# A change to a kernel

A Trainium2 kernel in Tile. Each change is traced through the code before it is run; then its result is given, and at the end why.

## The inputs

From the reference program:

~~~python
D_MODEL = 1024
BATCH = 1
SEQ = 512
DEPTH = 1
HEAD_DIM = 64
V_DIM = 2 * HEAD_DIM
N_HEADS = D_MODEL // V_DIM
D_QK = 2 * N_HEADS * HEAD_DIM
D_V = N_HEADS * V_DIM
D_CONV = D_MODEL
CONV_WIDTH = 31
D_FF = 4 * D_MODEL
N_BRANCH = 2
N_MOD = 6
ROPE_THETA = 10000.0
Q_BLOCK = 128
EPS = 1e-6
D_IN = 2 * D_CONV + 2 * D_QK + D_V + N_BRANCH * D_MODEL
kernel_name = "hybrid_conformer_diffattn_block"
_first_inputs = setup_inputs
_narrow_inputs = setup_inputs
~~~

The reference program's inputs, by name, type and shape:

~~~text
x: float32 [1, 512, 1024]
c: float32 [1, 1024]
w_ada: float32 [1, 1024, 6144]
b_ada: float32 [1, 6144]
pre_norm1: float32 [1, 1024]
post_norm1: float32 [1, 1024]
w_in: float32 [1, 1024, 7168]
conv_w: float32 [1, 31, 1024]
conv_b: float32 [1, 1024]
conv_ln_g: float32 [1, 1024]
conv_ln_b: float32 [1, 1024]
conv_w_out: float32 [1, 1024, 1024]
conv_b_out: float32 [1, 1024]
lambda_q1: float32 [1, 64]
lambda_k1: float32 [1, 64]
lambda_q2: float32 [1, 64]
lambda_k2: float32 [1, 64]
head_norm: float32 [1, 128]
w_o: float32 [1, 1024, 1024]
pre_norm2: float32 [1, 1024]
post_norm2: float32 [1, 1024]
w_ff1: float32 [1, 1024, 4096]
w_ff2: float32 [1, 4096, 1024]
~~~

## The kernel

This version passes the check below.

~~~python
from contextlib import ExitStack
import numpy as np
import concourse.bass as bass
import concourse.tile as tile
from concourse import mybir
from concourse.masks import make_causal_mask, make_identity
from concourse._compat import with_exitstack
F32 = mybir.dt.float32
F32R = mybir.dt.float32r
BF16 = mybir.dt.bfloat16
AF = mybir.ActivationFunctionType
ALU = mybir.AluOpType
AX = mybir.AxisListType
P = 128
D = 1024
T = 512
KT = D // P
NTB = T // P
NH = 8
HD = 64
CW = 31
PAD = CW - 1
UW = 544
DFF = 4 * D
EPS = 1e-6
LAM_INIT = 0.2
NEG = -1e30
CFG = {'raw': 3, 'hi': 3, 'lo': 3, 'ahead': 1, 'araw': 1, 'qk': 10, 'vb': 3, 'plane': 5, 'dma_u': 3, 'dma_g': 1, 'dma_r': 3, 'dma_c': 0, 'dma_o': 0, 'dma_f1': 0, 'dma_f2': 0, 'dma_first': 1, 'r_u': 0.7, 'r_g': 0.65, 'r_p': 0.5, 'r_c1': 0.45, 'r_c': 0.4, 'd1': 2.0, 'd2': 0.8, 'd3': 0.8, 'evac': 200, 'mod_pe': ((0, 0), (0, 1)), 'wa': 6, 'f_dve': 1, 'wn': 1, 'tail': 2, 'co_att': 7, 'nsplit': 2, 'lag': 8, 'rope_dma': 1, 'ada_dma': 0, 'r_a': 0.15, 'rb': 1, 'tail0': 0, 'sc_dve': 1, 'deep': 1, 'alb': 2, 'h2_act': 0, 'fpre': 2, 'mod_wait': 1, 'pin_mod': 0, 'pin_aT': 0, 'pin_oT': 0, 'ada_rl': 0, 'av_copy': 1, 'nfore': 2, 'kfore': 4, 'wo_at': 5}
def r32(ap):
    return ap.bitcast(F32R)
def halves(n=2):
    return [slice(i * T, (i + 1) * T) for i in range(n)]
@with_exitstack
def block_kernel(ctx, tc, io, out):
    nc = tc.nc
    w_in, w_ada = io["w_in"][0], io["w_ada"][0]
    w_co, w_o, w_ff1, w_ff2 = io["conv_w_out"][0], io["w_o"][0], io["w_ff1"][0], io["w_ff2"][0]
    x_src = io["x"][0].rearrange("(b p) d -> b p d", p=P)
    out_v = out[0].rearrange("(b p) d -> b p d", p=P)
    const = ctx.enter_context(tc.tile_pool(name="const", bufs=1))
    planes = ctx.enter_context(tc.tile_pool(name="planes", bufs=1))
    wp = ctx.enter_context(tc.tile_pool(name="wp", bufs=1))
    tmp = ctx.enter_context(tc.tile_pool(name="tmp", bufs=1))
    ps = ctx.enter_context(tc.tile_pool(name="ps", bufs=1, space=bass.MemoryType.PSUM))
    def plane(name):
        return tmp.tile([P, T], F32, tag="plane", name=name, bufs=CFG["plane"])
    def small(name, n):
        return tmp.tile([P, n], F32, tag="small", name=name, bufs=16)
    def ps_proj(name):
        return ps.tile([P, T], F32, tag="pj", name=name, bufs=2)
    def ps_wide(name):
        return ps.tile([P, 2, T], F32, tag="s", name=name, bufs=2)
    def ps_t(name):
        return ps.tile([P, T], F32, tag="t", name=name)
    def ps_o(name):
        return ps.tile([P, T], F32, tag="o", name=name)
    p0_stack = ExitStack()
    p0 = p0_stack.enter_context(tc.tile_pool(name="p0", bufs=1))
    pa = p0.tile([P, P], F32, name="pa")
    pb = p0.tile([P, P], F32, name="pb")
    pc = p0.tile([8, P], F32, name="pc")
    nc.sync.dma_start(pc, io["c"].rearrange("o (r c) -> (o r) c", c=P))
    nc.scalar.dma_start(pa[0:48], io["b_ada"].rearrange("o (r c) -> (o r) c", c=P))
    nc.scalar.dma_start(pa[48:56], io["pre_norm1"].rearrange("o (r c) -> (o r) c", c=P))
    x_sb = p0.tile([P, NTB, D], F32, name="x_sb")
    ident = const.tile([P, P], F32, name="ident")
    make_identity(nc, ident)
    cs = const.tile([P, KT], F32, name="cs")
    pt = ps_t("c_t")
    nc.tensor.transpose(pt[:, 0:8], pc, ident[0:8, 0:8])
    silu = nc.scalar.activation(cs, pt[:, 0:8], AF.Silu)
    def load_wa(k0, n):
        was = []
        for base in (D, 0):
            wa = p0.tile([P, KT, CFG["wn"] * P], F32, tag="wa", name="wa", bufs=CFG["wa"])
            c0 = base + k0 * P
            nc.sync.dma_start(wa[:, :, 0:n], w_ada[:, c0:c0 + n].rearrange("(k p) c -> p k c", p=P))
            was.append(wa)
        return was
    wa_first = load_wa(0, P)
    for tb in range(NTB):
        nc.sync.dma_start(x_sb[:, tb], x_src[tb])
    one = const.tile([P, 1], F32, name="one")
    nc.vector.memset(one, 1.0)
    onesd = const.tile([P, P], F32, name="onesd")
    nc.vector.memset(onesd, 1.0 / D)
    mhalf = const.tile([P, 4], F32, name="mhalf")
    nc.vector.memset(mhalf, -0.5)
    mone = const.tile([P, 1], F32, name="mone")
    nc.vector.memset(mone, -1.0)
    epsc = const.tile([P, 1], F32, name="epsc")
    nc.vector.memset(epsc, EPS)
    identr = const.tile([P, P], F32, name="identr")
    maskr = const.tile([P, P], F32, name="maskr")
    pac = const.tile([P, 56], F32, name="pac")
    pbc = const.tile([P, 57], F32, name="pbc")
    bada1 = const.tile([P, 48], F32, name="bada1")
    cw = const.tile([P, KT, CW], F32, name="cw")
    s1, sh1, s2, sh2, g1, g2 = (const.tile([P, KT], F32, name=n) for n in ("s1", "sh1", "s2", "sh2", "g1", "g2"))
    hnc = const.tile([P, 1], F32, name="hnc")
    neglam = const.tile([P, 1], F32, name="neglam")
    bada = pac[:, 0:48]
    pre1 = pac[:, 48:56]
    conv_b, ln_g, ln_b, b_out, pre2, post1, post2 = (pbc[:, 8 * i:8 * i + 8] for i in range(7))
    def group(slot, name, width=T):
        w = UW if slot == "U" else T
        pairs = [None] * (KT // 2)
        def at(ct, sl=slice(0, width)):
            i = ct // 2
            if pairs[i] is None:
                pairs[i] = planes.tile([P, 2, w], F32, tag=f"{slot}{i}", name=f"{name}{i}")
            return pairs[i][:, ct % 2, sl]
        def pair(i):
            at(2 * i)
            return pairs[i]
        at.pair = pair
        return at
    U, ACC, GC, GA = group("U", "u", PAD + T), group("ACC", "acc"), group("GC", "gc"), group("GA", "ga")
    HH, HL = group("HH", "hh"), group("HL", "hl")
    def rstd_of(dst, ms):
        nc.gpsimd.tensor_scalar(ms[:, 0:1], ms[:, 0:1], ms[:, 1:2] if ms.shape[1] == 2 else 0.0, EPS, ALU.add, ALU.add)
        nc.gpsimd.tensor_tensor(dst, ms[:, 0:1], mhalf[:, 0:1], ALU.pow)
    nsplit = {}
    def sub_w(hi, lo, raw, kind):
        nc.scalar.copy(r32(hi), raw)
        n = nsplit[kind] = nsplit.get(kind, 0) + 1
        every = CFG.get("dma_" + kind, 0)
        if kind == "first" and n <= CFG["f_dve"]:
            every = 0
        if every == 1 or (every > 1 and n % every):
            nc.scalar.activation(r32(lo), raw, AF.Copy, scale=-1.0)
            nc.gpsimd.dma_start(r32(lo), raw, accum_op=ALU.add)
        else:
            vec.tensor_tensor(r32(lo), raw, hi, ALU.subtract)
    def raw_tile(shape, name):
        return wp.tile(shape, F32, tag="raw", name=f"raw_{name}", bufs=CFG["raw"])
    def split_w(raw, shape, name, kind):
        hi = wp.tile(shape, F32, tag="hi", name=f"hi_{name}", bufs=CFG["hi"])
        lo = wp.tile(shape, F32, tag="lo", name=f"lo_{name}", bufs=CFG["lo"])
        sub_w(hi, lo, raw, kind)
        return hi, lo
    def w_cols(w, col, name, kind):
        raw = raw_tile([P, KT, P], name)
        nc.sync.dma_start(raw, w[:, col:col + P].rearrange("(k p) c -> p k c", p=P))
        return split_w(raw, [P, KT, P], name, kind)
    def w_v(g, kk):
        raw = raw_tile([P, 4, 2 * P], "v")
        c0 = 4 * D + 2 * g * P
        nc.sync.dma_start(raw, w_in[kk * T:(kk + 1) * T, c0:c0 + 2 * P].rearrange("(k p) c -> p k c", p=P))
        return split_w(raw, [P, 4, 2 * P], "v", "r")
    def w_rows(w, k, name, kind):
        raw = raw_tile([P, D], name)
        nc.sync.dma_start(raw, w[k * P:(k + 1) * P])
        return split_w(raw, [P, D], name, kind)
    w_specs, w_ready = [], []
    def next_w():
        while w_specs and len(w_ready) <= CFG["ahead"]:
            fn, *args = w_specs.pop(0)
            w_ready.append(fn(*args))
        return w_ready.pop(0)
    plog = []
    def mm3(o, sh, sl, mh, ml, first, last):
        nc.tensor.matmul(o, r32(sh), r32(mh), start=first, stop=False)
        nc.tensor.matmul(o, r32(sh), r32(ml), start=False, stop=False)
        plog[:] = [nc.tensor.matmul(o, r32(sl), r32(mh), start=False, stop=last)]
    vlog = []
    class Front:
        def __getattr__(self, name):
            op = getattr(nc.vector, name)
            def call(*args, **kw):
                ins = op(*args, **kw)
                vlog.append(ins.ins if hasattr(ins, "ins") else ins)
                return ins
            return call
    class Beside:
        def __getattr__(self, name):
            op = getattr(nc.vector, name)
            def call(*args, **kw):
                lag = CFG["lag"]
                if lag < 0 or len(vlog) <= lag:
                    return op(*args, **kw)
                with tc.issue_after(vlog[-1 - lag]):
                    return op(*args, **kw)
            return call
    vec, bgv = Front(), Beside()
    def ins_of(ins):
        return ins.ins if hasattr(ins, "ins") else ins
    def behind(on=True):
        return tc.issue_after(ins_of(plog[-1])) if on and plog else ExitStack()
    clk = dict(t=0.0, bg=0.0, ada=0.0, rate=0.0, resume=0.0)
    att_q, bg_q, ada_q = [], [], []
    def tick(dt):
        clk["t"] += dt
        clk["bg"] += dt * clk["rate"]
        while bg_q and clk["bg"] >= 1.0:
            clk["bg"] -= 1.0
            if next(bg_q[0], "end") == "end":
                bg_q.pop(0)
        clk["ada"] += dt * CFG["r_a"]
        while ada_q and clk["ada"] >= 1.0:
            clk["ada"] -= 1.0
            if next(ada_q[0], "end") == "end":
                ada_q.pop(0)
        while att_q and clk["t"] >= clk["resume"]:
            d = next(att_q[0], None)
            if d is None:
                att_q.pop(0)
            else:
                clk["resume"] = clk["t"] + d
    def drain_att():
        while att_q:
            if next(att_q[0], None) is None:
                att_q.pop(0)
    def drain_bg(left=0):
        while ada_q and not left:
            if next(ada_q[0], "end") == "end":
                ada_q.pop(0)
        while len(bg_q) > left:
            if next(bg_q[0], "end") == "end":
                bg_q.pop(0)
    def proj(mh, ml, o):
        hi, lo = next_w()
        for k in range(KT):
            mm3(o, hi[:, k], lo[:, k], mh(k), ml(k), k == 0, k == KT - 1)
            tick(0.65)
    nfirst = 3
    for ct in range(nfirst, KT):
        w_specs += [(w_cols, w_in, ct * P, "ua", "u"), (w_cols, w_in, D + ct * P, "ub", "u")]
    for ct in range(KT):
        w_specs.append((w_cols, w_in, 6 * D + ct * P, "gate", "g"))
    for g in range(NH // 2):
        for c0 in (2 * D, 3 * D, 2 * D + T, 3 * D + T):
            w_specs.append((w_cols, w_in, c0 + g * P, "qk", "r"))
        w_specs += [(w_v, g, 0), (w_v, g, 1)]
    conv_gates = (4, 5, 6, 7, 0, 1, 2, 3)
    for ct in conv_gates:
        w_specs.append((w_cols, w_in, 5 * D + ct * P, "gate", "g"))
    for ct in range(KT):
        w_specs.append((w_cols, w_co, ct * P, "co", "c"))
    cwr = p0.tile([CW, D], F32, name="cwr")
    lamv = p0.tile([P, 4, HD], F32, name="lamv")
    pt = ps_t("pa_t")
    nc.tensor.transpose(pt[:, 0:56], pa[0:56], ident[0:56, 0:56])
    nc.vector.tensor_copy(pac, pt[:, 0:56])
    nc.vector.tensor_scalar(bada1, bada, 1.0, None, ALU.add)
    ssx = small("ssx", NTB)
    rsx = small("rsx", NTB)
    for tb in range(NTB):
        junk = p0.tile([P, D], BF16, tag="junk", name="junk")
        with tc.issue_after(silu.ins if hasattr(silu, "ins") else silu):
            nc.scalar.activation(junk, x_sb[:, tb], AF.Square, scale=D ** -0.5, accum_out=ssx[:, tb:tb + 1])
        rstd_of(rsx[:, tb:tb + 1], ssx[:, tb:tb + 1])
        nc.vector.tensor_scalar(x_sb[:, tb], x_sb[:, tb], rsx[:, tb:tb + 1], None, ALU.mult)
    grp_s = [ps_wide("g0"), ps_wide("g1")]
    grp = [ps_proj("g2"), ps_proj("g3"), grp_s[0][:, 0], grp_s[0][:, 1], grp_s[1][:, 0], grp_s[1][:, 1]]
    def first_chunk(k):
        raw = raw_tile([P, 2, nfirst * P], "f")
        rows = w_in[k * P:(k + 1) * P]
        nc.sync.dma_start(raw[:, 0], rows[:, 0:nfirst * P])
        nc.sync.dma_start(raw[:, 1], rows[:, D:D + nfirst * P])
        return split_w(raw, [P, 2, nfirst * P], "f", "first")
    for k0, nk in (((0, 1), (1, 1), (2, 2), (4, 2), (6, 2)) if CFG["wn"] == 2 else [(k, 1) for k in range(KT)]):
        n = nk * P
        was = load_wa(k0, n) if k0 else wa_first
        firsts = [first_chunk(k0 + j) for j in range(nk)]
        on_pe = [(k0, i) in CFG["mod_pe"] for i in range(2)]
        accs = [None if on_pe[i] else p0.tile([P, CFG["wn"] * P], F32, tag="acc", name="acc", bufs=4) for i in range(2)]
        for q in range(KT):
            for wa, acc in zip(was, accs):
                if acc is None:
                    continue
                if q == 0:
                    nc.vector.tensor_scalar(acc[:, 0:n], wa[:, 0, 0:n], cs[:, 0:1], None, ALU.mult)
                else:
                    nc.vector.scalar_tensor_tensor(acc[:, 0:n], wa[:, q, 0:n], cs[:, q:q + 1], acc[:, 0:n], ALU.mult, ALU.add)
        for j in range(nk):
            k = k0 + j
            po = ps_o("mod")
            js = slice(j * P, (j + 1) * P)
            for i in range(2):
                if on_pe[i]:
                    for q in range(KT):
                        nc.tensor.matmul(po[:, i:i + 1], was[i][:, q, js], cs[:, q:q + 1], start=q == 0, stop=q == KT - 1)
                else:
                    nc.tensor.matmul(po[:, i:i + 1], accs[i][:, js], one, start=True, stop=True)
            nc.vector.scalar_tensor_tensor(s1[:, k:k + 1], po[:, 0:1], bada1[:, 8 + k:9 + k], pre1[:, k:k + 1], ALU.add, ALU.mult)
            nc.vector.tensor_scalar(sh1[:, k:k + 1], po[:, 1:2], bada[:, k:k + 1], None, ALU.add)
            pt = ps_t("xT")
            for tb in range(NTB):
                nc.tensor.transpose(pt[:, tb * P:(tb + 1) * P], x_sb[:, tb, k * P:(k + 1) * P], ident)
            h = plane("h")
            nc.scalar.activation(r32(HH(k)), pt, AF.Identity, bias=sh1[:, k:k + 1], scale=s1[:, k:k + 1])
            nc.scalar.activation(h, pt, AF.Identity, bias=sh1[:, k:k + 1], scale=s1[:, k:k + 1])
            nc.vector.tensor_tensor(r32(HL(k)), h, HH(k), ALU.subtract)
            hi, lo = firsts[j]
            for i in range(2 * nfirst):
                sl = (slice(None), i % 2, slice((i // 2) * P, (i // 2 + 1) * P))
                mm3(grp[i], hi[sl], lo[sl], HH(k), HL(k), k == 0, k == KT - 1)
    for i, n in enumerate(("conv_b", "conv_ln_g", "conv_ln_b", "conv_b_out", "pre_norm2", "post_norm1", "post_norm2")):
        nc.sync.dma_start(pb[8 * i:8 * i + 8], io[n].rearrange("o (r c) -> (o r) c", c=P))
    nc.sync.dma_start(pb[56:57], io["head_norm"])
    nc.sync.dma_start(cwr, io["conv_w"][0])
    for i, n in enumerate(("lambda_q1", "lambda_q2", "lambda_k1", "lambda_k2")):
        nc.sync.dma_start(lamv[:, i], io[n][0].partition_broadcast(P))
    maskf = p0.tile([P, P], F32, name="maskf")
    make_causal_mask(nc, maskf, NEG)
    nc.vector.tensor_copy(r32(maskr), maskf)
    nc.vector.tensor_copy(r32(identr), ident)
    pt = ps_t("pb_t")
    nc.tensor.transpose(pt[:, 0:57], pb[0:57], ident[0:57, 0:57])
    nc.vector.tensor_copy(pbc, pt[:, 0:57])
    nc.vector.tensor_scalar(hnc, pbc[:, 56:57], (1.0 - LAM_INIT) * float(P) ** 0.5, None, ALU.mult)
    po = ps_o("cw_t")
    for ct in range(KT):
        nc.tensor.transpose(po[:, ct * CW:(ct + 1) * CW], cwr[:, ct * P:(ct + 1) * P], ident[0:CW, 0:CW])
    nc.vector.tensor_copy(cw, po[:, 0:KT * CW].rearrange("p (k c) -> p k c", c=CW))
    for i in range(KT // 2):
        nc.gpsimd.memset(U.pair(i)[:, :, 0:PAD], 0.0)
    lprod = p0.tile([P, 2, HD], F32, name="lprod")
    lsum = small("lsum", 2)
    nc.vector.tensor_tensor(lprod, lamv[:, 0:2], lamv[:, 2:4], ALU.mult)
    nc.vector.tensor_reduce(lsum, lprod, AX.X, ALU.add)
    lexp = small("lexp", 2)
    nc.scalar.activation(lexp, lsum, AF.Exp)
    nc.vector.tensor_tensor(neglam, lexp[:, 1:2], lexp[:, 0:1], ALU.subtract)
    nc.vector.tensor_scalar(neglam, neglam, -LAM_INIT, None, ALU.add)
    p0_stack.close()
    att_stack = ExitStack()
    ap_ = att_stack.enter_context(tc.tile_pool(name="att", bufs=1))
    cosT = ap_.tile([P, T], F32, name="cosT")
    sinT = ap_.tile([P, T], F32, name="sinT")
    nc.sync.dma_start(cosT, io["cos"])
    nc.sync.dma_start(sinT, io["sin"])
    u_done = [False] * KT
    def conv_steps():
        for c0 in range(0, KT, 2):
            for j in range(CW):
                for ct in (c0, c0 + 1):
                    while not u_done[ct]:
                        yield
                    src = U(ct, slice(j, j + T))
                    wcol = cw[:, ct, j:j + 1]
                    if j == 0:
                        nc.scalar.activation(ACC(ct), src, AF.Identity, bias=conv_b[:, ct:ct + 1], scale=wcol)
                    else:
                        bgv.scalar_tensor_tensor(ACC(ct), src, wcol, ACC(ct), ALU.mult, ALU.add)
                yield
    CH, CL = group("U", "ch"), group("ACC", "cl")
    def conv_norm():
        tot = plane("tot")
        bgv.tensor_tensor(tot, ACC(0), ACC(1), ALU.add)
        for ct in range(2, KT):
            bgv.tensor_tensor(tot, tot, ACC(ct), ALU.add)
            if ct % 2:
                yield
        mean = ap_.tile([P, T], F32, tag="rl", name="mean")
        pm = ps_t("mean")
        nc.tensor.matmul(pm, onesd, tot, start=True, stop=True)
        nc.scalar.copy(mean, pm)
        yield
        sqs = plane("sqs")
        for ct in range(KT):
            bgv.tensor_tensor(ACC(ct), ACC(ct), mean, ALU.subtract)
            if ct == 0:
                nc.scalar.activation(sqs, ACC(ct), AF.Square)
            else:
                sq = plane("sq")
                nc.scalar.activation(sq, ACC(ct), AF.Square)
                bgv.tensor_tensor(sqs, sqs, sq, ALU.add)
            yield
        pv = ps_t("var")
        nc.tensor.matmul(pv, onesd, sqs, start=True, stop=True)
        rl = ap_.tile([P, T], F32, tag="rl", name="rl")
        nc.scalar.activation(rl, pv, AF.Sqrt, bias=epsc)
        for i in range(4):
            bgv.reciprocal(rl[:, i * P:(i + 1) * P], rl[:, i * P:(i + 1) * P])
        yield
        for c0 in range(0, KT, 2):
            zs = [plane("z"), plane("z")]
            for ct, z in zip((c0, c0 + 1), zs):
                bgv.tensor_tensor(z, ACC(ct), rl, ALU.mult)
                nc.scalar.activation(z, z, AF.Silu, bias=ln_b[:, ct:ct + 1], scale=ln_g[:, ct:ct + 1])
            for ct, z in zip((c0, c0 + 1), zs):
                nc.scalar.copy(r32(CH(ct)), z)
                bgv.tensor_tensor(r32(CL(ct)), z, CH(ct), ALU.subtract)
            yield
    def ada_cols(base, half, dst):
        col = base * D + half * T
        if CFG["ada_dma"]:
            acc = wp.tile([P, T], F32, tag="ada", name="ada")
            for q in range(KT):
                raw = acc if q == 0 else wp.tile([P, T], F32, tag="araw", name="raw_a", bufs=CFG["araw"])
                nc.sync.dma_start(raw, w_ada[q * P:(q + 1) * P, col:col + T])
                nc.scalar.activation(raw, raw, AF.Copy, scale=cs[:, q:q + 1])
                if q:
                    nc.gpsimd.dma_start(acc, raw, accum_op=ALU.add)
                yield
        else:
            acc = plane("ada") if base == 5 or not CFG["ada_rl"] else ap_.tile([P, T], F32, tag="rl", name="ada")
            for q in range(0, KT, 2):
                raw = wp.tile([P, 2, T], F32, tag="araw", name="raw_a", bufs=CFG["araw"])
                nc.sync.dma_start(raw, w_ada[q * P:(q + 2) * P, col:col + T].rearrange("(k p) c -> p k c", p=P))
                for i in range(2):
                    if q + i == 0:
                        bgv.tensor_scalar(acc, raw[:, 0], cs[:, 0:1], None, ALU.mult)
                    else:
                        bgv.scalar_tensor_tensor(acc, raw[:, i], cs[:, q + i:q + i + 1], acc, ALU.mult, ALU.add)
                yield
        for _ in range(CFG["mod_wait"]):
            yield
        with behind(CFG["pin_mod"]):
            po = ps_t("modc")
            for i in range(4):
                nc.tensor.transpose(po[:, i * P:(i + 1) * P], acc[:, i * P:(i + 1) * P], ident)
        sl = slice(half * 4, half * 4 + 4)
        b = bada[:, base * 8 + half * 4:base * 8 + half * 4 + 4]
        bgv.tensor_reduce(dst[:, sl], po.rearrange("p (k c) -> p k c", c=P), AX.X, ALU.add)
        bgv.tensor_tensor(dst[:, sl], dst[:, sl], b, ALU.add)
    def modulations():
        for base, dst in ((4, s2), (3, sh2), (2, g1)):
            for half in range(2):
                yield from ada_cols(base, half, dst)
        bgv.scalar_tensor_tensor(s2, s2, 1.0, pre2, ALU.add, ALU.mult)
        bgv.tensor_tensor(g1, g1, post1, ALU.mult)
    def gate_mod():
        for half in range(2):
            yield from ada_cols(5, half, g2)
        bgv.tensor_tensor(g2, g2, post2, ALU.mult)
    def gate_rows(cols, slot):
        rows = post.tile([P, 2, T], F32, tag=slot, name=f"rows_{slot}")
        for half in range(2):
            dg = plane("diag")
            for i in range(4):
                ct = half * 4 + i
                vec.tensor_scalar(dg[:, i * P:(i + 1) * P], ident, cols[:, ct:ct + 1], float(D), ALU.mult, ALU.mult)
            po = ps_t("rows")
            nc.tensor.matmul(po, onesd, dg, start=True, stop=True)
            nc.scalar.copy(rows[:, half], po)
        return rows
    bg_q += [conv_steps(), conv_norm()]
    ada_q.append(modulations())
    def glu(ct, pa_, pb_):
        sg = plane("sg")
        with tc.high_priority(offset=CFG["evac"]):
            nc.scalar.activation(sg, pb_, AF.Sigmoid)
            vec.tensor_tensor(U(ct, slice(PAD, PAD + T)), pa_, sg, ALU.mult)
        u_done[ct] = True
    for ct in range(nfirst):
        glu(ct, grp[2 * ct], grp[2 * ct + 1])
    clk["rate"] = CFG["r_u"]
    for ct in range(nfirst, KT):
        o = ps_wide("uab")
        proj(HH, HL, o[:, 0])
        proj(HH, HL, o[:, 1])
        glu(ct, o[:, 0], o[:, 1])
    def gate(dst, ct):
        o = ps_proj("gate")
        proj(HH, HL, o)
        with tc.high_priority(offset=CFG["evac"]):
            nc.scalar.activation(dst(ct), o, AF.Sigmoid)
    def rope_a(is_q, name):
        o = ps_proj(name)
        proj(HH, HL, o)
        f, sw = plane("qf"), plane("qs")
        with tc.high_priority(offset=CFG["evac"]):
            evac = nc.scalar.activation(f, o, AF.Copy, scale=HD ** -0.5 if is_q else 1.0)
        vec.tensor_tensor(sw, f, sinT, ALU.mult)
        vec.tensor_tensor(f, f, cosT, ALU.mult)
        for b in range(4):
            s = (b ^ 1) * 32
            nc.gpsimd.dma_start(f[b * 32:(b + 1) * 32], sw[s:s + 32], accum_op=ALU.add)
        return is_q, name, f, evac
    def rope_b(g, part, after):
        is_q, name, f, _ = part
        def qk(n):
            return ap_.tile([P, T], F32, tag="qk", name=f"{name}_{n}", bufs=CFG["qk"])
        A, B = slice(0, HD), slice(HD, P)
        hi, lo = plane(f"{name}hi"), plane(f"{name}lo")
        with tc.issue_after(after) if CFG["rb"] else ExitStack():
            nc.scalar.copy(r32(hi), f)
        vec.tensor_tensor(r32(lo), f, hi, ALU.subtract)
        t0, t1 = qk("t0"), qk("t1")
        if is_q:
            for t, half in ((t0, A), (t1, B)):
                nc.scalar.dma_start(t[A], hi[half])
            for t, half in ((t0, A), (t1, B)):
                nc.sync.dma_start(t[B], lo[half])
            return t0, t1
        i = 2 * (1 - g % 2) + int(name[1]) - 1
        kl = planes.tile([P, 2, T], F32, tag=f"GC{i}", name=f"kl{i}")
        for t, half in ((t0, A), (t1, B)):
            for rows in (A, B):
                nc.scalar.dma_start(t[rows], hi[half])
        for j, half in enumerate((A, B)):
            for rows in (A, B):
                nc.sync.dma_start(kl[rows, j], lo[half])
        return t0, t1, kl
    def v_tiles(g, between):
        hl = [next_w(), next_w()]
        vts = [ap_.tile([P, NTB, 2 * P], F32, tag="v", name="vt", bufs=CFG["vb"]) for j in range(2)]
        for b0 in (0, 2):
            o = ps_proj("v")
            for i in range(2):
                sl = slice((b0 + i) * P, (b0 + i + 1) * P)
                for k in range(KT):
                    hi, lo = hl[k // 4]
                    mm3(o[:, i * 2 * P:(i + 1) * 2 * P], HH(k, sl), HL(k, sl), hi[:, k % 4], lo[:, k % 4], k == 0, k == KT - 1)
                    tick(0.33)
            ov = o.rearrange("p (b j c) -> p b j c", j=2, c=P)
            for j in range(2):
                vh, vl = vts[j][:, b0:b0 + 2, 0:P], vts[j][:, b0:b0 + 2, P:]
                with tc.high_priority(offset=CFG["evac"]):
                    evac = nc.scalar.copy(r32(vh), ov[:, :, j])
                    vec.tensor_tensor(r32(vl), ov[:, :, j], vh, ALU.subtract)
            if b0 == 0:
                last = between(ins_of(evac))
        return vts, last
    tails = []
    def heads(g, q, kk, vts):
        units = [(j, qb) for j in range(2) for qb in range(NTB)]
        probs, acc = {}, {}
        def scores(j, qb):
            n = (qb + 1) * P
            qs = slice(qb * P, n)
            if qb == 0:
                acc[j] = [small("l", 2 * NTB), None]
            lsm = acc[j][0]
            s = ps_wide("s")
            for b in range(2):
                qt, kt, kl = q[b][j], kk[b][j], kk[b][2]
                o = s[:, b, 0:n]
                nc.tensor.matmul(o, r32(qt[:, qs]), r32(kt[:, 0:n]), start=True, stop=False)
                nc.tensor.matmul(o, r32(qt[:, qs]), r32(kl[:, j, 0:n]), start=False, stop=False)
                nc.tensor.matmul(s[:, b, qs], r32(identr), r32(maskr), start=False, stop=True)
            nm = small("nm", 2)
            vec.tensor_reduce(nm, s[:, :, 0:n], AX.X, ALU.max, negate=True)
            p = [ap_.tile([P, T], F32, tag=f"p{b}", name=f"p{b}", bufs=2 - b) for b in range(2)]
            for b in (1, 0):
                nc.scalar.activation(p[b][:, 0:n], s[:, b, 0:n], AF.Exp, bias=nm[:, b:b + 1],
                                     accum_out=lsm[:, b * NTB + qb:b * NTB + qb + 1])
            f, r1 = small("f", 1), small("r1", 1)
            nc.gpsimd.tensor_tensor(r1, lsm[:, NTB + qb:NTB + qb + 1], mone, ALU.pow)
            vec.scalar_tensor_tensor(f, lsm[:, qb:qb + 1], neglam, r1, ALU.mult, ALU.mult)
            vec.scalar_tensor_tensor(p[0][:, 0:n], p[1][:, 0:n], f, p[0][:, 0:n], ALU.mult, ALU.add)
            probs[j, qb] = p[0]
        def turn(j, qb):
            n = (qb + 1) * P
            a = probs[j, qb]
            pt = ps_t("aT")
            with behind(CFG["pin_aT"]):
                for kb in range(qb + 1):
                    ks = slice(kb * P, (kb + 1) * P)
                    nc.tensor.transpose(pt[:, ks], a[:, ks], ident)
            ah = ap_.tile([P, T], F32, tag="ah", name="ah", bufs=2)
            al = ap_.tile([P, T], F32, tag="al", name="al", bufs=CFG["alb"])
            nc.scalar.copy(r32(ah[:, 0:n]), pt[:, 0:n])
            vec.tensor_tensor(r32(al[:, 0:n]), pt[:, 0:n], ah[:, 0:n], ALU.subtract)
            probs[j, qb] = ah, al
        def weigh(j, qb):
            if qb == 0:
                acc[j][1] = ps_o("av")
            po = acc[j][1]
            ah, al = probs.pop((j, qb))
            v = vts[j]
            o = po[:, qb % 2 * 2 * P:(qb % 2 + 1) * 2 * P]
            for kb in range(qb + 1):
                ks = slice(kb * P, (kb + 1) * P)
                nc.tensor.matmul(o, r32(ah[:, ks]), r32(v[:, kb]), start=kb == 0, stop=False)
            for kb in range(qb + 1):
                ks = slice(kb * P, (kb + 1) * P)
                nc.tensor.matmul(o[:, 0:P], r32(al[:, ks]), r32(v[:, kb, 0:P]), start=False, stop=kb == qb)
        def out_part(j, qb):
            po = acc[j][1]
            if qb == 0:
                acc[j] += [ap_.tile([P, T], F32, tag="on", name="on", bufs=2), small("ss", NTB)]
            on, ss = acc[j][2:]
            if qb % 2 == 0:
                return
            o2 = on[:, (qb - 1) * P:(qb + 1) * P].rearrange("p (b c) -> p b c", c=P)
            p2 = po.rearrange("p (b h c) -> p b h c", b=2, c=P)
            nc.scalar.copy(o2, p2[:, :, 1])
            vec.tensor_tensor(o2, p2[:, :, 0], o2, ALU.add)
            for b in (qb - 1, qb):
                junk = ap_.tile([P, P], BF16, tag="junk", name="junk3")
                nc.scalar.activation(junk, on[:, b * P:(b + 1) * P], AF.Square, accum_out=ss[:, b:b + 1])
        def norm(j):
            lsm, po, on, ss = acc[j]
            l2 = small("l2", NTB)
            vec.tensor_tensor(l2, lsm[:, 0:NTB], lsm[:, 0:NTB], ALU.mult)
            vec.scalar_tensor_tensor(l2, l2, P * EPS, ss, ALU.mult, ALU.add)
            rs = small("rs", NTB)
            nc.gpsimd.tensor_tensor(rs, l2, mhalf, ALU.pow)
            tails.append((2 * g + j, on, rs))
        def scale_out():
            h, on, rs = tails[0]
            v = on.rearrange("p (b c) -> p b c", c=P)
            vec.tensor_tensor(v, v, rs.unsqueeze(2).broadcast_to([P, NTB, P]), ALU.mult)
        def turn_back():
            h, on, rs = tails.pop(0)
            pt = ps_t("oT")
            with behind(CFG["pin_oT"]):
                for qb in range(NTB):
                    qs = slice(qb * P, (qb + 1) * P)
                    nc.tensor.transpose(pt[:, qs], on[:, qs], ident)
            vec.scalar_tensor_tensor(GA(h), pt, hnc, GA(h), ALU.mult, ALU.mult)
        nu, deep = len(units), CFG["deep"]
        scores(*units[0])
        yield CFG["d2"]
        for i in range(nu + deep):
            if i + 1 < nu:
                scores(*units[i + 1])
                yield CFG["d1"]
            if i < nu:
                turn(*units[i])
                yield CFG["d2"]
            if i < deep:
                continue
            u = units[i - deep]
            weigh(*u)
            out_part(*u)
            if u[1] == NTB - 1:
                norm(u[0])
            elif tails and u[1] == min(CFG["tail0"], CFG["tail"]):
                scale_out()
            if tails and u[1] == CFG["tail"]:
                turn_back()
            yield CFG["d3"]
        if g == NH // 2 - 1:
            scale_out()
            yield CFG["d1"]
            turn_back()
    clk["rate"] = CFG["r_g"]
    for ct in range(KT):
        gate(GA, ct)
    for g in range(NH // 2):
        clk["rate"] = CFG["r_p"]
        qk, part = [], None
        for is_q, name in ((True, "q1"), (False, "k1"), (True, "q2"), (False, "k2")):
            nxt = rope_a(is_q, name)
            if part:
                qk.append(rope_b(g, part, ins_of(nxt[3])))
            part = nxt
        vts, k2 = v_tiles(g, lambda after: rope_b(g, part, after))
        q1, k1, q2 = qk
        drain_att()
        att_q.append(heads(g, (q1, q2), (k1, k2), vts))
    clk["rate"] = CFG["r_c1"]
    for ct in conv_gates:
        gate(GC, ct)
    drain_bg()
    clk["rate"] = CFG["r_c"]
    YH, YL = group("GC", "yh"), group("GA", "yl")
    post = None
    WOH, WOL = [], []
    def load_wo():
        k = len(WOH)
        pool, th, tl = (planes, f"HH{k}", f"HL{k}") if k < 4 else (post, f"a{k - 4}", f"b{k - 4}")
        WOH.append(pool.tile([P, D], F32, tag=th, name="woh"))
        WOL.append(pool.tile([P, D], F32, tag=tl, name="wol"))
        raw = raw_tile([P, D], "wo")
        nc.sync.dma_start(raw, w_o[k * P:(k + 1) * P])
        sub_w(WOH[k], WOL[k], raw, "o")
    def merge(i):
        ys = []
        for ct in (2 * i, 2 * i + 1):
            ys.append(plane("y"))
            vec.tensor_tensor(ys[-1], GC(ct), GA(ct), ALU.add)
        for ct, y in zip((2 * i, 2 * i + 1), ys):
            nc.scalar.copy(r32(YH(ct)), y)
            vec.tensor_tensor(r32(YL(ct)), y, YH(ct), ALU.subtract)
    def end_attention():
        drain_att()
        drain_bg()
        att_stack.close()
        return ctx.enter_context(tc.tile_pool(name="post", bufs=1))
    for ct in range(KT):
        if ct == CFG["co_att"]:
            post = end_attention()
        o = ps_proj("yc")
        proj(CH, CL, o)
        with tc.high_priority(offset=CFG["evac"]):
            vec.scalar_tensor_tensor(GC(ct), o, b_out[:, ct:ct + 1], GC(ct), ALU.add, ALU.mult)
        if ct % 2 and ct < KT - 1:
            merge(ct // 2)
        if CFG["wo_at"] <= ct < CFG["wo_at"] + 4:
            load_wo()
    if post is None:
        post = end_attention()
    merge(KT // 2 - 1)
    while len(WOH) < KT:
        load_wo()
    x2 = [post.tile([P, 2, T], F32, tag=f"x{tb}", name=f"x2{tb}") for tb in range(NTB)]
    def X(i):
        return x2[i // 2][:, i % 2]
    for tb in range(NTB):
        nc.sync.dma_start(x2[tb].rearrange("p h c -> p (h c)"), x_src[tb])
    G1 = gate_rows(g1, "g1r")
    for c in range(DFF // P):
        w_specs.append((w_cols, w_ff1, c * P, "ff1", "f1"))
    nkf = DFF // P
    nend = 8
    for c in range(nkf - nend):
        w_specs.append((w_rows, w_ff2, c, "ff2", "f2"))
    def residual(tb, hv, gr):
        ss = small("ss2", 2)
        ts = []
        for i in range(2):
            junk = plane("junk2")
            nc.scalar.activation(junk, hv[i], AF.Square, scale=D ** -0.5, accum_out=ss[:, i:i + 1])
            t = plane("t")
            vec.tensor_tensor(t, hv[i], gr[:, i], ALU.mult)
            ts.append(t)
        rs = small("rs2", 1)
        rstd_of(rs, ss)
        for i in range(2):
            xs = X(2 * tb + i)
            vec.scalar_tensor_tensor(xs, ts[i], rs, xs, ALU.mult, ALU.add)
    H2H, H2L = group("U", "h2h"), group("ACC", "h2l")
    def second_norm(tb):
        ss = small("ss3", 2)
        for i in range(2):
            junk = plane("junk3")
            nc.scalar.activation(junk, X(2 * tb + i), AF.Square, scale=D ** -0.5, accum_out=ss[:, i:i + 1])
        rs = small("rs3", 1)
        rstd_of(rs, ss)
        tsl = slice(tb * P, (tb + 1) * P)
        for i in range(2):
            xn = plane("xn")
            vec.tensor_scalar(xn, X(2 * tb + i), rs, None, ALU.mult)
            pt = ps_t("x2T") if i == 0 else ps_o("x2T")
            h = plane("h2")
            for q in range(4):
                qs = slice(q * P, (q + 1) * P)
                nc.tensor.transpose(pt[:, qs], xn[:, qs], ident)
            for q in range(4):
                ct = 4 * i + q
                qs = slice(q * P, (q + 1) * P)
                if i == CFG["h2_act"]:
                    nc.scalar.activation(h[:, qs], pt[:, qs], AF.Identity, bias=sh2[:, ct:ct + 1], scale=s2[:, ct:ct + 1])
                else:
                    vec.tensor_scalar(h[:, qs], pt[:, qs], s2[:, ct:ct + 1], sh2[:, ct:ct + 1], ALU.mult, ALU.add)
            for q in range(2):
                pi = 2 * i + q
                src = h[:, 2 * q * P:2 * (q + 1) * P].rearrange("p (q c) -> p q c", c=P)
                nc.scalar.copy(r32(H2H.pair(pi)[:, :, tsl]), src)
                vec.tensor_tensor(r32(H2L.pair(pi)[:, :, tsl]), src, H2H.pair(pi)[:, :, tsl], ALU.subtract)
    def y_part(o, tb, k0, k1):
        tsl = slice(tb * P, (tb + 1) * P)
        for half, hs in enumerate(halves()):
            for k in range(k0, k1):
                mm3(o[:, half], YH(k, tsl), YL(k, tsl), WOH[k][:, hs], WOL[k][:, hs], k == 0, k == KT - 1)
    nfore = CFG["nfore"]
    os_ = [ps_wide("y") for _ in range(nfore)]
    for tb in range(nfore):
        y_part(os_[tb], tb, 0, CFG["kfore"])
    for tb in range(NTB):
        if tb < nfore:
            o = os_[tb]
            y_part(o, tb, CFG["kfore"], KT)
        else:
            o = ps_wide("y")
            y_part(o, tb, 0, KT)
        residual(tb, (o[:, 0], o[:, 1]), G1)
        second_norm(tb)
    F0, F1 = group("HH", "f0"), group("HL", "f1")
    F2 = [None] * KT
    def fplane(c):
        if c < 16:
            return F0(c) if c < 8 else F1(c - 8)
        i = (c - 16) // 2
        if F2[i] is None:
            F2[i] = post.tile([P, 2, T], F32, tag=f"{'ab'[i // 4]}{i % 4}", name="f2")
        return F2[i][:, c % 2]
    def f_split(c, fh, fl):
        nc.scalar.copy(r32(fh), fplane(c))
        vec.tensor_tensor(r32(fl), fplane(c), fh, ALU.subtract)
    f_ready = []
    def f_next(c):
        fh, fl = plane("fh"), plane("fl")
        f_split(c, fh, fl)
        f_ready.append((fh, fl))
        return f_ready
    (ada_q if CFG["ada_dma"] else bg_q).append(gate_mod())
    clk["rate"] = 0.2
    for c in range(DFF // P):
        o = ps_proj("ff1")
        hi, lo = next_w()
        spans = ((0, 3 * P), (3 * P, T)) if c < CFG["nsplit"] else ((0, T),)
        for a, b in spans:
            for k in range(KT):
                mm3(o[:, a:b], hi[:, k], lo[:, k], H2H(k, slice(a, b)), H2L(k, slice(a, b)), k == 0, k == KT - 1)
                if c > 3:
                    tick(0.65)
        r = plane("r")
        nc.scalar.activation(r, o, AF.Relu)
        nc.scalar.activation(fplane(c), r, AF.Square)
        if c == DFF // P - 3:
            drain_bg()
            G2 = gate_rows(g2, "g1r")
            for c0 in range(CFG["fpre"]):
                f_next(c0)
    sa, sb = ps_wide("f0"), ps_wide("f1")
    fo = [(sa[:, 0], sa[:, 1]), (sb[:, 0], sb[:, 1]), (ps_t("f4"), ps_o("f5")), (ps_proj("f6"), ps_proj("f7"))]
    for c in range(nkf - nend):
        hi, lo = next_w()
        fh, fl = f_ready.pop(0) if f_ready else f_next(c).pop(0)
        for tb in range(NTB):
            tsl = slice(tb * P, (tb + 1) * P)
            for half, hs in enumerate(halves()):
                mm3(fo[tb][half], fh[:, tsl], fl[:, tsl], hi[:, hs], lo[:, hs], c == 0, False)
    LA, LB = group("ACC", "la"), group("U", "lb")
    FH, FL = group("HH", "fh"), group("HL", "fl")
    W2H = [planes.tile([P, D], F32, tag=f"{'GC' if i < 4 else 'GA'}{i % 4}", name="w2h") for i in range(nend)]
    def lo_plane(i, half):
        q = 2 * (i % 4) + half
        return LA(q) if i < 4 else LB(q)
    for i in range(nend):
        c = nkf - nend + i
        raw = raw_tile([P, D], "w2")
        nc.sync.dma_start(raw, w_ff2[c * P:(c + 1) * P])
        nc.scalar.copy(r32(W2H[i]), raw)
        for half, hs in enumerate(halves()):
            vec.tensor_tensor(r32(lo_plane(i, half)), raw[:, hs], W2H[i][:, hs], ALU.subtract)
        f_split(c, FH(i), FL(i))
    for tb in range(NTB):
        tsl = slice(tb * P, (tb + 1) * P)
        for half, hs in enumerate(halves()):
            for i in range(nend):
                mm3(fo[tb][half], FH(i, tsl), FL(i, tsl), W2H[i][:, hs], lo_plane(i, half), False, i == nend - 1)
        residual(tb, fo[tb], G2)
        for half, hs in enumerate(halves()):
            nc.sync.dma_start(out_v[tb][:, hs], X(2 * tb + half))
_INS = ["x", "c", "w_ada", "b_ada", "pre_norm1", "post_norm1", "w_in", "conv_w", "conv_b", "conv_ln_g",
        "conv_ln_b", "conv_w_out", "conv_b_out", "lambda_q1", "lambda_k1", "lambda_q2", "lambda_k2",
        "head_norm", "w_o", "pre_norm2", "post_norm2", "w_ff1", "w_ff2"]
def rope_tables():
    half = HD // 2
    inv = np.float32(10000.0) ** (-np.arange(0, HD, 2, dtype=np.float32) / np.float32(HD))
    ang = inv[:, None] * np.arange(T, dtype=np.float32)[None, :]
    cos, sin = np.cos(ang), np.sin(ang)
    return np.concatenate([cos] * 4), np.concatenate([sin, -sin] * 2)
def build(arrays):
    import concourse.bacc as _bacc
    nc = _bacc.Bacc("TRN2", target_bir_lowering=False, num_devices=1)
    io = {}
    for n, a in arrays.items():
        io[n.removeprefix("in_").removesuffix("_dram")] = nc.dram_tensor(
            n, a.shape, mybir.dt.from_np(a.dtype), kind="ExternalInput").ap()
    out = nc.dram_tensor("out_0_dram", (1, T, D), F32, kind="ExternalOutput").ap()
    with tile.TileContext(nc) as tc:
        block_kernel(tc, io, out)
    return nc
def kernel(**inputs):
    from concourse.bass_utils import run_bass_kernel_spmd as _run
    arrays = {f"in_{n}_dram": np.ascontiguousarray(np.asarray(inputs[n])) for n in _INS}
    arrays["in_cos_dram"], arrays["in_sin_dram"] = rope_tables()
    nc = build(arrays)
    r = _run(nc, [arrays], core_ids=[0])
    return r.results[0]["out_0_dram"]
~~~

## The check

Each version is built for the chip and then run in the instruction-level simulator with its race detector on. The run must end, and the outputs must be finite and agree with the reference within bounds. A version can fail by a data race, a semaphore race, a deadlock, NaN or inf, wrong values, a read of memory that it has not written, or a refusal by the build. The simulator fills memory that was never written with NaN and refuses most reads of bytes that still belong to an earlier tile. Tile gives a tile its slot at its first write; tiles of one tag take their slots in the order in which the code first writes them, while other ready work may be reordered; a deadlock over slots is found when the kernel is built.

## Change 1, to the kernel above

~~~diff
--- before.py
+++ after.py
@@ -25,7 +25,7 @@
 EPS = 1e-6
 LAM_INIT = 0.2
 NEG = -1e30
-CFG = {'raw': 3, 'hi': 3, 'lo': 3, 'ahead': 1, 'araw': 1, 'qk': 10, 'vb': 3, 'plane': 5, 'dma_u': 3, 'dma_g': 1, 'dma_r': 3, 'dma_c': 0, 'dma_o': 0, 'dma_f1': 0, 'dma_f2': 0, 'dma_first': 1, 'r_u': 0.7, 'r_g': 0.65, 'r_p': 0.5, 'r_c1': 0.45, 'r_c': 0.4, 'd1': 2.0, 'd2': 0.8, 'd3': 0.8, 'evac': 200, 'mod_pe': ((0, 0), (0, 1)), 'wa': 6, 'f_dve': 1, 'wn': 1, 'tail': 2, 'co_att': 7, 'nsplit': 2, 'lag': 8, 'rope_dma': 1, 'ada_dma': 0, 'r_a': 0.15, 'rb': 1, 'tail0': 0, 'sc_dve': 1, 'deep': 1, 'alb': 2, 'h2_act': 0, 'fpre': 2, 'mod_wait': 1, 'pin_mod': 0, 'pin_aT': 0, 'pin_oT': 0, 'ada_rl': 0, 'av_copy': 1, 'nfore': 2, 'kfore': 4, 'wo_at': 5}
+CFG = {'raw': 3, 'hi': 3, 'lo': 3, 'ahead': 1, 'araw': 1, 'qk': 10, 'vb': 3, 'plane': 5, 'dma_u': 3, 'dma_g': 1, 'dma_r': 3, 'dma_c': 0, 'dma_o': 0, 'dma_f1': 0, 'dma_f2': 0, 'dma_first': 1, 'r_u': 0.7, 'r_g': 0.65, 'r_p0': 0.7, 'r_p': 0.5, 'r_c': 0.4, 'd1': 2, 'd2': 0.6, 'd3': 0.6, 'evac': 200, 'mod_pe': ((0, 0), (0, 1)), 'wa': 6, 'f_dve': 1, 'wn': 1, 'tail': 2, 'co_att': 7, 'nsplit': 2, 'lag': 8, 'rope_dma': 1, 'ada_dma': 0, 'r_a': 0.15, 'rb': 1, 'tail0': 0, 'sc_dve': 1, 'deep': 1, 'alb': 2, 'h2_act': 0, 'fpre': 2, 'mod_wait': 1, 'pin_mod': 0, 'pin_aT': 0, 'pin_oT': 0, 'ada_rl': 0, 'av_copy': 1, 'nfore': 2, 'kfore': 4, 'wo_at': 5}
 def r32(ap):
     return ap.bitcast(F32R)
 def halves(n=2):
@@ -86,8 +86,6 @@
     nc.vector.memset(onesd, 1.0 / D)
     mhalf = const.tile([P, 4], F32, name="mhalf")
     nc.vector.memset(mhalf, -0.5)
-    mone = const.tile([P, 1], F32, name="mone")
-    nc.vector.memset(mone, -1.0)
     epsc = const.tile([P, 1], F32, name="epsc")
     nc.vector.memset(epsc, EPS)
     identr = const.tile([P, P], F32, name="identr")
@@ -227,14 +225,11 @@
     for ct in range(nfirst, KT):
         w_specs += [(w_cols, w_in, ct * P, "ua", "u"), (w_cols, w_in, D + ct * P, "ub", "u")]
     for ct in range(KT):
-        w_specs.append((w_cols, w_in, 6 * D + ct * P, "gate", "g"))
+        w_specs += [(w_cols, w_in, 5 * D + ct * P, "gate", "g"), (w_cols, w_in, 6 * D + ct * P, "gate", "g")]
     for g in range(NH // 2):
         for c0 in (2 * D, 3 * D, 2 * D + T, 3 * D + T):
             w_specs.append((w_cols, w_in, c0 + g * P, "qk", "r"))
         w_specs += [(w_v, g, 0), (w_v, g, 1)]
-    conv_gates = (4, 5, 6, 7, 0, 1, 2, 3)
-    for ct in conv_gates:
-        w_specs.append((w_cols, w_in, 5 * D + ct * P, "gate", "g"))
     for ct in range(KT):
         w_specs.append((w_cols, w_co, ct * P, "co", "c"))
     cwr = p0.tile([CW, D], F32, name="cwr")
@@ -332,6 +327,7 @@
     nc.sync.dma_start(cosT, io["cos"])
     nc.sync.dma_start(sinT, io["sin"])
     u_done = [False] * KT
+    kl_left = [NH // 2 - 1]
     def conv_steps():
         for c0 in range(0, KT, 2):
             for j in range(CW):
@@ -375,7 +371,9 @@
         for i in range(4):
             bgv.reciprocal(rl[:, i * P:(i + 1) * P], rl[:, i * P:(i + 1) * P])
         yield
-        for c0 in range(0, KT, 2):
+        for c0 in (2, 4, 6, 0):
+            while c0 == 0 and kl_left[0]:
+                yield
             zs = [plane("z"), plane("z")]
             for ct, z in zip((c0, c0 + 1), zs):
                 bgv.tensor_tensor(z, ACC(ct), rl, ALU.mult)
@@ -438,7 +436,7 @@
             nc.scalar.copy(rows[:, half], po)
         return rows
     bg_q += [conv_steps(), conv_norm()]
-    ada_q.append(modulations())
+    (ada_q if CFG["ada_dma"] else bg_q).append(modulations())
     def glu(ct, pa_, pb_):
         sg = plane("sg")
         with tc.high_priority(offset=CFG["evac"]):
@@ -453,11 +451,13 @@
         proj(HH, HL, o[:, 0])
         proj(HH, HL, o[:, 1])
         glu(ct, o[:, 0], o[:, 1])
-    def gate(dst, ct):
-        o = ps_proj("gate")
-        proj(HH, HL, o)
-        with tc.high_priority(offset=CFG["evac"]):
-            nc.scalar.activation(dst(ct), o, AF.Sigmoid)
+    clk["rate"] = CFG["r_g"]
+    for ct in range(KT):
+        for dst in (GC, GA):
+            o = ps_proj("gate")
+            proj(HH, HL, o)
+            with tc.high_priority(offset=CFG["evac"]):
+                nc.scalar.activation(dst(ct), o, AF.Sigmoid)
     def rope_a(is_q, name):
         o = ps_proj(name)
         proj(HH, HL, o)
@@ -482,18 +482,25 @@
         t0, t1 = qk("t0"), qk("t1")
         if is_q:
             for t, half in ((t0, A), (t1, B)):
-                nc.scalar.dma_start(t[A], hi[half])
+                nc.sync.dma_start(t[A], hi[half])
             for t, half in ((t0, A), (t1, B)):
                 nc.sync.dma_start(t[B], lo[half])
             return t0, t1
-        i = 2 * (1 - g % 2) + int(name[1]) - 1
-        kl = planes.tile([P, 2, T], F32, tag=f"GC{i}", name=f"kl{i}")
+        if name == "k2":
+            kl = [qk("lo0"), qk("lo1")]
+        else:
+            if g < NH // 2 - 1:
+                both = planes.tile([P, 2, UW], F32, tag="U0", name="kl")
+                kl_left[0] -= 1
+            else:
+                both = ap_.tile([P, 2, T], F32, tag="v", name="kl", bufs=CFG["vb"])
+            kl = [both[:, 0, 0:T], both[:, 1, 0:T]]
         for t, half in ((t0, A), (t1, B)):
             for rows in (A, B):
-                nc.scalar.dma_start(t[rows], hi[half])
+                nc.sync.dma_start(t[rows], hi[half])
         for j, half in enumerate((A, B)):
             for rows in (A, B):
-                nc.sync.dma_start(kl[rows, j], lo[half])
+                nc.sync.dma_start(kl[j][rows], lo[half])
         return t0, t1, kl
     def v_tiles(g, between):
         hl = [next_w(), next_w()]
@@ -530,7 +537,7 @@
                 qt, kt, kl = q[b][j], kk[b][j], kk[b][2]
                 o = s[:, b, 0:n]
                 nc.tensor.matmul(o, r32(qt[:, qs]), r32(kt[:, 0:n]), start=True, stop=False)
-                nc.tensor.matmul(o, r32(qt[:, qs]), r32(kl[:, j, 0:n]), start=False, stop=False)
+                nc.tensor.matmul(o, r32(qt[:, qs]), r32(kl[j][:, 0:n]), start=False, stop=False)
                 nc.tensor.matmul(s[:, b, qs], r32(identr), r32(maskr), start=False, stop=True)
             nm = small("nm", 2)
             vec.tensor_reduce(nm, s[:, :, 0:n], AX.X, ALU.max, negate=True)
@@ -538,9 +545,9 @@
             for b in (1, 0):
                 nc.scalar.activation(p[b][:, 0:n], s[:, b, 0:n], AF.Exp, bias=nm[:, b:b + 1],
                                      accum_out=lsm[:, b * NTB + qb:b * NTB + qb + 1])
-            f, r1 = small("f", 1), small("r1", 1)
-            nc.gpsimd.tensor_tensor(r1, lsm[:, NTB + qb:NTB + qb + 1], mone, ALU.pow)
-            vec.scalar_tensor_tensor(f, lsm[:, qb:qb + 1], neglam, r1, ALU.mult, ALU.mult)
+            f = small("f", 1)
+            vec.reciprocal(f, lsm[:, NTB + qb:NTB + qb + 1])
+            vec.scalar_tensor_tensor(f, lsm[:, qb:qb + 1], neglam, f, ALU.mult, ALU.mult)
             vec.scalar_tensor_tensor(p[0][:, 0:n], p[1][:, 0:n], f, p[0][:, 0:n], ALU.mult, ALU.add)
             probs[j, qb] = p[0]
         def turn(j, qb):
@@ -629,11 +636,8 @@
             scale_out()
             yield CFG["d1"]
             turn_back()
-    clk["rate"] = CFG["r_g"]
-    for ct in range(KT):
-        gate(GA, ct)
     for g in range(NH // 2):
-        clk["rate"] = CFG["r_p"]
+        clk["rate"] = CFG["r_p"] if g else CFG["r_p0"]
         qk, part = [], None
         for is_q, name in ((True, "q1"), (False, "k1"), (True, "q2"), (False, "k2")):
             nxt = rope_a(is_q, name)
@@ -644,10 +648,7 @@
         q1, k1, q2 = qk
         drain_att()
         att_q.append(heads(g, (q1, q2), (k1, k2), vts))
-    clk["rate"] = CFG["r_c1"]
-    for ct in conv_gates:
-        gate(GC, ct)
-    drain_bg()
+    drain_bg(1)
     clk["rate"] = CFG["r_c"]
     YH, YL = group("GC", "yh"), group("GA", "yl")
     post = None
~~~

### Trace

1. The diff, in order.
 - CFG: `r_c1` goes, `r_p0` 0.7 comes, and `d2` and `d3` become 0.6.
 - `mone` is deleted.
 - `w_specs` interleaves the 5D and 6D gate columns, and the late 5D block goes.
 - `kl_left = [3]` is added.
 - The last loop of `conv_norm` runs (2, 4, 6, 0) and waits on `kl_left` before 0.
 - `modulations()` moves to `bg_q`.
 - Both gates run before the heads, PSUM tag `pj`.
 - `rope_b` issues its scalar DMAs from sync. The low part of k1 moves from tags GC to `U0` (g 0..2) or `v` (g 3). The low part of k2 moves to two `qk` tiles.
 - `scores` indexes `kl[j]`, and a vector reciprocal replaces the GpSimd power.
 - `drain_bg(1)` replaces `drain_bg()`.

2. Names and weight order. The remaining CFG reads have keys, and `r_c1` has no reader left. `mone` had one reader, which is gone. Specs pop as 5D then 6D for each ct, while `for dst in (GC, GA)` consumes them in that order; the qk, v and co specs follow. Each projection gets its own weights.

3. Shapes. `both` in U0 is [P, 2, 544] and its views are `both[:, 0, 0:T]`, 512 wide. In `v`, [P, 2, 512] is 4096 bytes per partition, equal to [P, 4, 256]. `kl[j][:, 0:n]` receives rows A and B from `lo[half]`, so all 128 partitions are written before the matmul. No pool grows.

4. Reciprocal. `vec.reciprocal(f, lsm[...])` is a VectorE operation on SBUF. The next line uses `f` as both input and output at equal addresses, element for element, so each element is read before it is overwritten. Tile tracks the same-engine dependency that the Trainium skill says needs a semaphore.

5. Is U0 still being convolved when `kl` of g 0 takes it? Ticks before the heads give 80 × 0.65 × 0.7 = 36.4 steps, then 128 × 0.65 × 0.65 = 54.08, in total 90.48. The pair c0 = 0 uses steps 1 to 31. All reads of U(0) and U(1) are traced long before `kl`, and the slot waits for them.

6. When does `conv_norm` reach c0 = 0? g 0 adds 31.36 × 0.7 = 21.95 (112.43), g 1 adds 15.68 (128.11), g 2 ends at 143.79. `conv_steps` takes 125 calls, its end included. `conv_norm` yields 3 (sums), 1 (mean), 8 (squares), 1 (variance), then c0 = 2, 4, 6, so c0 = 0 is call 142, 27.8 time units into g 2. `kl_left` reached 0 at the k1 `rope_b` of g 2, near 15.6, so the wait falls through.

7. Suspicion: CH(0), tag U0, is written in the code before `heads(2)` is even queued, though those heads still read `kl` of g 2. Tile's release of a tile depends on all its accessors, later ones included. So the copy `nc.scalar.copy(r32(CH(ct)), z)` waits for the last score matmul of `heads(2)`, and no stale byte is read. What remains is a deadlock question, because both `z` planes stay held.

8. Planes in g 3, five slots. Call 144 starts `modulations` at 0.4 and takes `ada`: z, z, ada. q1 takes f and sw. `modc` comes at call 149, 10.42 units, just after 16 ticks (10.4); k1's f and sw and q1's hi and lo are therefore coded before the second `ada`. With z, z, f_q1, f_k1 and hi_q1 held, lo_q1 has no slot until z goes. The second `ada` stands behind it, and so does the second `modc` (call 154, tick 32, 20.8 units), which owns PSUM tag `t`.

9. Does `heads(2)` need that second `modc` before its last score? Running the delays by ticks: score 5 at 16.25, turn 4 at 18.85, score 6 at 20.15, turn 5 at about 22.45, score 7 at about 23.8. So turn 5 does queue behind the second `modc`. The tempting cycle is z → score 7 → p0 slot → turn 5 → `modc` → ada → z.

10. Step 9's chain is wrong in one link. `kl` is read by the score matmul, not by the exponential that writes p0. The matmul of unit 7 needs a `s` slot, two buffers, so unit 5's. That slot is freed by unit 5's maximum and exponentials, whose p0 (two buffers) needs unit 3's p0, freed by turn 3 at 14.95 and the transposes in it. That is before the second `modc`. p1, one buffer, needs only unit 4's combine. Score 7 issues, `kl` is released, CH(0) is copied, z is freed, lo_q1 and `ada` proceed. The cycle is open.

11. The same question in g 2 and g 1. `lo` of k1 waits for U0, that is for score 7 of the earlier heads, which again needs turn 3. In g 2 `mean` is traced at 1.8 units and depends on `tot` from g 1; `var` is call 138, 19.8 units, after turn 3. `sqs` holds one plane while f, f, hi, lo take four: five fit, and sw and sq pass through before. In g 1 no background work uses tag `t`.

12. `qk`: each group now takes 2 + 2 + 2 + 4 = 10 of 10. The next q1 and k1 need four tiles; score 3 of the earlier heads frees its five j = 0 tiles. Parts of q2 and k2 wait for score 7. Heads use no `plane`, `pj` or weight tile, and though turn 5 queues for tag `t` behind the second `modc`, score 7 by step 10 does not need it, so nothing leads back from score 7.

13. `v`, three buffers: `kl` of g 3 takes the slot of the second v tile of g 1, whose heads are drained. The two v tiles of g 3 then wait for `heads(2)`, which needs nothing from g 3. All three are live together for `heads(3)`, exactly three.

14. CL and order 2, 4, 6, 0: both z of a pair read ACC before CL takes that slot. The co projection reads CH only after all four pairs are coded, since `conv_norm` ends at call 143.

15. `drain_bg(1)`: the queue then holds `modulations` alone, and the co ticks, or at the latest `end_attention`, drain it, before g1, s2 and sh2 are read. GC gates are complete before their use in co. `merge(2)` at ct 5 follows `turn_back` of head 5, coded early in `heads(3)`; `merge(3)` follows the drain.

16. DMAs moved from scalar to sync are plain copies with tracked dependencies, so the shared queue is not needed for order.

17. Weighing. No race, shape or dtype fault was found. The riskiest access is CH(0) in U0 under a live `kl`, with z planes held; the two `s` buffers, which let score 7 issue without turn 5, close it. The forecast is a pass, with a slot deadlock as the main remaining doubt.

Verdict before the run: it passes the check (chance of passing: 75 in 100).

### Result

The version passed the check. It also gave the right result on a Trainium2 chip.

## Why change 1 passed

A near version deadlocked:

~~~text
DeadlockException: Deadlock detected!
Tile ch0_3272 (needed by I-3273, InstTensorCopy from kernel.py::381) is waiting for a slot of tag 'U0' of pool 'planes' (bufs=1); all of that tag's slots are held by kl0_3106.
Tile s_3596 (needed by I-3597, InstMatmult from kernel.py::532) is waiting for a slot of tag 's' (without tag= or offset=, a tile's tag is its name) of pool 'ps' (bufs=2); all of that tag's slots are held by s_3530, s_3550.
Tile kl1_3389 (needed by I-3394, InstDMACopy from kernel.py::496) is waiting for a slot of tag 'U1' of pool 'planes' (bufs=1); all of that tag's slots are held by ch1_3335.
[cut]
~~~

From that version to this one:

~~~diff
--- before.py
+++ after.py
@@ -328,5 +328,5 @@
     nc.sync.dma_start(sinT, io["sin"])
     u_done = [False] * KT
-    conv_at = [0, 0]
+    kl_left = [NH // 2 - 1]
     def conv_steps():
         for c0 in range(0, KT, 2):
@@ -341,5 +341,4 @@
                     else:
                         bgv.scalar_tensor_tensor(ACC(ct), src, wcol, ACC(ct), ALU.mult, ALU.add)
-                conv_at[:] = [c0 // 2, j]
                 yield
     CH, CL = group("U", "ch"), group("ACC", "cl")
@@ -373,5 +372,7 @@
             bgv.reciprocal(rl[:, i * P:(i + 1) * P], rl[:, i * P:(i + 1) * P])
         yield
-        for c0 in range(0, KT, 2):
+        for c0 in (2, 4, 6, 0):
+            while c0 == 0 and kl_left[0]:
+                yield
             zs = [plane("z"), plane("z")]
             for ct, z in zip((c0, c0 + 1), zs):
@@ -486,7 +487,13 @@
                 nc.sync.dma_start(t[B], lo[half])
             return t0, t1
-        b = int(name[1]) - 1
-        print("conv at", g, name, conv_at)
-        kl = planes.tile([P, 2, UW], F32, tag=f"U{b}", name=f"kl{b}")
+        if name == "k2":
+            kl = [qk("lo0"), qk("lo1")]
+        else:
+            if g < NH // 2 - 1:
+                both = planes.tile([P, 2, UW], F32, tag="U0", name="kl")
+                kl_left[0] -= 1
+            else:
+                both = ap_.tile([P, 2, T], F32, tag="v", name="kl", bufs=CFG["vb"])
+            kl = [both[:, 0, 0:T], both[:, 1, 0:T]]
         for t, half in ((t0, A), (t1, B)):
             for rows in (A, B):
@@ -494,5 +501,5 @@
         for j, half in enumerate((A, B)):
             for rows in (A, B):
-                nc.sync.dma_start(kl[rows, j, 0:T], lo[half])
+                nc.sync.dma_start(kl[j][rows], lo[half])
         return t0, t1, kl
     def v_tiles(g, between):
@@ -531,5 +538,5 @@
                 o = s[:, b, 0:n]
                 nc.tensor.matmul(o, r32(qt[:, qs]), r32(kt[:, 0:n]), start=True, stop=False)
-                nc.tensor.matmul(o, r32(qt[:, qs]), r32(kl[:, j, 0:n]), start=False, stop=False)
+                nc.tensor.matmul(o, r32(qt[:, qs]), r32(kl[j][:, 0:n]), start=False, stop=False)
                 nc.tensor.matmul(s[:, b, qs], r32(identr), r32(maskr), start=False, stop=True)
             nm = small("nm", 2)
~~~

The easiest place to break is a low part of a k tile and a CH tile sharing a U slot. In the near version k2 of every group takes `tag=f"U{b}"`, that is U1, and CH pairs run from 0 upward. Recounted with the printed rates, in g 2 kl0 is coded at 15.6 units, CH pair 0 (call 139) at about 21.8, pair 1 (call 140) at about 24.1, and kl1 only at about 26.1.

The message fits: `kl1_3389` waits for U1, held by `ch1_3335`; `ch0_3272` waits for U0, held by `kl0_3106`. CH1 is freed only by the `co` projections, which also need CH0. CH0 needs kl0's score readers, and each score unit also needs kl1. The waiting `s_3596` is likely a later unit behind two stuck ones.

Here `kl = [qk("lo0"), qk("lo1")]` takes k2 out of U1. The `v` branch takes g 3 out of U0, and `(2, 4, 6, 0)` with `while c0 == 0 and kl_left[0]` keeps CH0 behind the third and last `kl` in U0. No k low part then waits for a CH tile. That first writes of one tag come in code order is from the check's text; the message shows slots held by tiles whose readers have not ended.

The trace in hindsight. The forecast was right. Step 6 is right: call 142 codes CH(0) at about 28.1 units of g 2, after the third `kl` at 15.6. The near version too codes CH pair 0 after its kl0 of g 2, so this alone does not decide. Step 13 accounts for g 3 in `v`, but its "which needs nothing from g 3" is false: by step 9, turn 5 of `heads(2)` queues for tag `t` behind the second `modc`, which is coded in g 3 and needs an `ada` plane behind q1's lo.

Step 11 is false in "sw and sq pass through before": the squares of ct 6 and 7 are calls 136 and 137, at 16.25 and 18.2 units, after lo of k1 at 15.6.

Step 17 says the two `s` buffers "close it"; the near version has the same two and deadlocked. They open only the plane chain; moving k2 out of U1 was not named as the protection.

The pass settles the slot doubts of steps 8 to 13 for this build. No step rested on left-out lines.

To carry over. When a short-lived tile borrows a slot that a later long-lived tile will own, place every borrower's first write and every owner's first write in code order, and check that no borrower comes after an owner whose release depends on that borrower's readers.
